# A change to a kernel

A Trainium2 kernel in Tile. Each change is traced through the code before it is run; then its result is given, and at the end why.

## The inputs

From the reference program:

~~~python
D_MODEL = 1024
BATCH = 1
SEQ = 1024
DEPTH = 1
DEC_BATCH = 1
DEC_SEQ = 1024
PAST_LEN = 128
N_MEM = 256
DA_HEADS = 4
DA_DH = D_MODEL // 16
DA_DV = 2 * DA_DH
DA_W = DA_HEADS * DA_DV
CV_W = D_MODEL // 4
CONV_K = 3
MX_HEADS = 4
MX_DH = D_MODEL // 16
MX_W = MX_HEADS * MX_DH
MIX_W = DA_W + CV_W + MX_W
QK_W = 2 * DA_HEADS * DA_DH
SPLITS = (QK_W, QK_W, DA_W, DA_W, CV_W, CV_W, CV_W, CV_W, MX_W, MX_W)
IN_W = sum(SPLITS)
ROPE_THETA = 500000.0
ROT_DIM = DA_DH // 4
Q_BLOCK = 128
ALPHA = (2 * DEPTH) ** 0.25
BETA = (8 * DEPTH) ** -0.25
LN_EPS = 1e-5
kernel_name = "hybrid_diffattn_shortconv_memxattn_encoder"
_first_inputs = setup_inputs
_narrow_inputs = setup_inputs
~~~

The reference program's inputs, by name, type and shape:

~~~text
x_prompt: float32 [1, 1024, 1024]
x_sample: float32 [1, 1024, 1024]
mem_prompt: float32 [1, 256, 1024]
mem_sample: float32 [1, 256, 1024]
in_ln_g: float32 [1024]
in_ln_b: float32 [1024]
w_in: float32 [1, 1024, 3584]
w_mem_kv: float32 [1, 1024, 512]
lam_q1: float32 [1, 64]
lam_k1: float32 [1, 64]
lam_q2: float32 [1, 64]
lam_k2: float32 [1, 64]
subln_g: float32 [1, 128]
conv_w: float32 [1, 3, 256]
w_o: float32 [1, 1024, 1024]
ln_g: float32 [1, 1024]
ln_b: float32 [1, 1024]
~~~

## The kernel

This version passes the check below. Parts that the changes do not touch are left out, as marked.

~~~python
import heapq
import math
from contextlib import ExitStack
import numpy as np
import concourse.bass as bass
import concourse.tile as tile
from concourse import mybir
from concourse.masks import make_identity
from concourse._compat import with_exitstack
F32 = mybir.dt.float32
F32R = mybir.dt.float32r
AF = mybir.ActivationFunctionType
ALU = mybir.AluOpType
AX = mybir.AxisListType
PSUM = bass.MemoryType.PSUM
DRAM = bass.MemoryType.DRAM
P = 128
D = 1024
S = 1024
HS = 512
KB = D // P
H = 4
DH = 64
NMEM = 256
ROT = 16
THETA = 500000.0
ALPHA = 2.0 ** 0.25
EPS = 1e-5
LAM_INIT = 0.8 - 0.6 * math.exp(0.0)
QSCALE = DH ** -0.5
Q0, K0, V0, G0 = 0, 512, 1024, 1536
CB, CC, CH, CG = 2048, 2304, 2560, 2816
QM, GM = 3072, 3328
MKV = 3584
X1, X2, X3 = 3000, 4200, 6200
PD = 1000
TX = (8600, 10600, 14400, 16400, 20500, 22500, 26500, 28500)
TN, TM = 2300, 4500
N0, N1 = 19700, 34000
P2 = 2000
WS = 2500, 5000
W0, W1 = 2500, 1500
LAG = 2200
FD = 800
# ... lines 45 to 50 stand in the diff
WD = 2600
SETS = (("Q", 4), ("K", 4), ("V", 4), ("G", 4), ("CB", 2), ("CC", 2), ("CH", 2), ("CG", 2),
        ("QM", 2), ("GM", 2), ("MK", 2), ("MV", 2))
TILE = {}
for _n, _c in SETS:
    for _j in range(_c):
        TILE[_n, _j] = len(TILE)
NT = len(TILE)
SWAP = list(range(8, 16)) + list(range(8)) + list(range(16, 32))
MEMORDER = (0, 2, 1, 3)
def rope_tables():
    inv = (np.float32(THETA) ** (-np.arange(0, ROT, 2, dtype=np.float32) / np.float32(ROT))).astype(np.float32)
    ang = np.arange(S, dtype=np.float32)[:, None] * inv[None, :]
    cos, sin = np.cos(ang).astype(np.float32).T, np.sin(ang).astype(np.float32).T
    out = np.zeros((P, 2, S), np.float32)
# ... lines 66 to 70 left out
class Flow:
    def __init__(self):
        self.t, self.n, self.due = 0.0, 0, []
    def pe(self, ns):
        self.t += ns
        while self.due and self.due[0][0] <= self.t:
            heapq.heappop(self.due)[2]()
    def after(self, ns, fn):
        done = []
        def once():
            if not done:
                done.append(True)
                fn()
        self.n += 1
        heapq.heappush(self.due, (self.t + ns, self.n, once))
        return once
# ... lines 87 to 91 left out
def encoder(ctx, tc, x0, x1, xt1, memt, wt, wo, cols, lam4, rope, ln_rows, y0, y1):
    nc = tc.nc
    X, Y = (x0, x1), (y0, y1)
    fl = Flow()
    after = fl.after
    ctx.enter_context(tc.manual_schedule())
    pool = ctx.enter_context(tc.tile_pool(name="sb", bufs=1))
    dram = ctx.enter_context(tc.tile_pool(name="dr", bufs=1, space=DRAM))
    psS = ctx.enter_context(tc.tile_pool(name="psS", bufs=2, space=PSUM))
# ... lines 101 to 103 left out
    BUFS = dict(wraw=2, wh=2, wl=2, kh=2, kl=2, qh=3, ql=3, vh=2, vl=2, e0=8, ev=5, gt=2, og=2, r0=4, small=16)
    def sb(shape, dt, tag, name):
        return pool.tile(shape, dt, tag=tag, name=name, bufs=BUFS.get(tag, 1))
    def bank(shape, name):
        return psX.tile(shape, F32, tag="x", name=name)
    dma = nc.sync.dma_start
    V, G, A, T = nc.vector, nc.gpsimd, nc.scalar, nc.tensor
    def hi_of(out, x, scale=1.0):
        G.tensor_scalar(out, x, scale, 1.0, op0=ALU.mult, op1=ALU.mult)
    def lo_of(out, x, hi, eng=None):
        (eng or V).tensor_tensor(out, x, hi.bitcast(F32), op=ALU.subtract)
    def flat(t, offset, ap):
        return bass.AP(tensor=t.tensor, offset=t.offset + offset, ap=ap)
    const = {}
    def constants():
        ident = const["ident"] = pool.tile([P, P], F32, name="ident")
        make_identity(nc, ident)
        ones = const["ones"] = pool.tile([P, 1], F32, name="ones")
        G.memset(ones, 1.0)
        mhalf = const["mhalf"] = pool.tile([P, 8], F32, name="mhalf")
        G.memset(mhalf, -0.5)
        ccol = const["ccol"] = pool.tile([P, 32], F32, name="ccol")
# ... lines 126 to 132 stand in the diff
        V.tensor_scalar(gain, ccol[:, 22:23], 0.5 * (1.0 - LAM_INIT), None, op0=ALU.mult)
        cwh = const["cwh"] = pool.tile([P, 2, 3], F32, name="cwh")
        V.tensor_scalar(cwh, ccol[:, 16:22].rearrange("p (j k) -> p j k", j=2), 0.5, None, op0=ALU.mult)
        lpr = sb([P, 2, DH], F32, "sq", "lpr")
        V.tensor_tensor(lpr[:, 0], lamt[:, 0], lamt[:, 1], op=ALU.mult)
        V.tensor_tensor(lpr[:, 1], lamt[:, 2], lamt[:, 3], op=ALU.mult)
        ls = pool.tile([P, 2], F32, name="ls")
        V.reduce_sum(ls, lpr, axis=AX.X)
        le = pool.tile([P, 2], F32, name="le")
        lam = pool.tile([P, 1], F32, name="lam")
        lamneg = const["lamneg"] = pool.tile([P, 1], F32, name="lamneg")
        def close():
            V.tensor_scalar(lam, le[:, 0:1], le[:, 1:2], LAM_INIT, op0=ALU.subtract, op1=ALU.add)
            V.tensor_scalar(lamneg, lam, -1.0, None, op0=ALU.mult)
        after(3000, lambda: A.activation(le, ls, AF.Exp))
        after(6000, close)
    def dt_(shape, name):
        return dram.tile(shape, F32, name=name)
    g_d = [dt_([H, P, S], f"gate{g}") for g in range(2)]
    gm_d = [dt_([2, P, S], f"gm{g}") for g in range(2)]
    km_d = dt_([2, P, 2 * NMEM], "km")
# ... lines 154 to 159 stand in the diff
    def new_hT(half):
        for k in range(KB):
            for n in "hl":
                hT[n, k, half] = sb([P, HS], F32R, f"{n}{k}_{half}", f"hT{n}{k}_{half}")
    def row_stats(g, t, xt):
        st = stats[g]
        bs = sb([P, 2, 6], F32, "small", "bs")
        for j in range(2):
            V.bn_stats(bs[:, j, :], xt[:, j * HS:(j + 1) * HS])
        mv = sb([P, 2], F32, "small", "mv")
        V.bn_aggr(mv, bs)
        nm = sb([P, 2], F32, "small", "nm")
        V.tensor_scalar(nm[:, 0:1], mv[:, 0:1], -1.0, None, op0=ALU.mult)
        V.tensor_scalar(nm[:, 1:2], mv[:, 1:2], EPS, None, op0=ALU.add)
        def finish():
            G.tensor_tensor(st[:, 1, t:t + 1], nm[:, 1:2], const["mhalf"][:, 0:1], op=ALU.pow)
            G.tensor_tensor(st[:, 0, t:t + 1], nm[:, 0:1], st[:, 1, t:t + 1], op=ALU.mult)
        after(PD, finish)
    xs = []
    def load_x(t):
        xs.append(sb([P, D], F32, ("kh", "kh", "kl", "kl", "cy", "th", "vh", "vl")[t], "x"))
        dma(xs[t], X[0][t * P:(t + 1) * P, :])
    def norm_tile(t):
        st = stats[0]
        A.activation(xs[t], xs[t], AF.Identity, bias=st[:, 0, t:t + 1], scale=st[:, 1, t:t + 1])
    def norm_transpose(half, kb):
        gcol, bcol = const["ccol"][:, 0:8], const["ccol"][:, 8:16]
        pt = psS.tile([P, S], F32, tag="s", name="pt")[:, 0:HS]
        for i in range(4):
            T.transpose(pt[:, i * P:(i + 1) * P], xs[4 * half + i][:, kb * P:(kb + 1) * P], const["ident"])
        hf = sb([P, HS], F32, "ev", "hf")
        A.activation(hf, pt, AF.Identity, bias=bcol[:, kb:kb + 1], scale=gcol[:, kb:kb + 1])
        hi_of(hT["h", kb, half], hf)
        lo_of(hT["l", kb, half], hf, hT["h", kb, half])
        fl.pe(440)
    def keep_stats():
        def turn():
            pw = bank([16, P], "pst")
            T.transpose(pw, stats[1].rearrange("p i t -> p (i t)"), const["ident"])
            rw = sb([16, P], F32, "ev", "strw")
            A.activation(rw, pw, AF.Copy)
            fl.pe(110)
            after(800, lambda: dma(st_d.rearrange("i (t c) -> (i t) c", c=P), rw))
        extra.append((fl.t, turn))
    def stats_step(t):
        x = sb([P, D], F32, "cu" if t % 2 else "cy", "xs")
        dma(x, X[1][t * P:(t + 1) * P, :])
# ... lines 207 to 211 left out
    def park_rows(half, kb):
        gcol, bcol = const["ccol"][:, 0:8], const["ccol"][:, 8:16]
        c = slice(half * HS, half * HS + HS)
        if kb == 0:
            rowsh[half] = sb([P, 2, HS], F32, "vm", "strow")
            dma(rowsh[half], flat(st_d, half * HS, [[0, P], [S, 2], [1, HS]]))
        rows, tag = rowsh[half], ("kmh", "kml")[kb % 2]
        x = sb([P, HS], F32, "ev", "xt")
        dma(x, xt1[kb * P:(kb + 1) * P, c])
# ... lines 221 to 225 left out
        def close():
            G.tensor_tensor(x, x, shift, op=ALU.add)
            hi = sb([P, HS], F32R, tag, "hhi")
            hi_of(hi, x)
            def low():
                V.tensor_tensor(x, x, hi.bitcast(F32), op=ALU.subtract)
                after(2000, lambda: dma(h_d[half][kb, 0], hi.bitcast(F32)))
                after(2000, lambda: dma(h_d[half][kb, 1], x))
            after(X3 - X2, low)
        after(X1, begin)
        after(X2, close)
    rowsh = {}
    def fetch_rows(half, gap):
        new_hT(half)
        def step(kb):
            for i, n in enumerate("hl"):
                dma(hT[n, kb, half].bitcast(F32), h_d[half][kb, i])
        for kb in range(KB):
            after(kb * gap, lambda kb=kb: step(kb))
    raws, split, parked, sets = {}, {}, {}, [0]
    def weights_load(key, c=slice(0, D)):
        if key in split:
            return
        if key in parked:
            tags = ("wh", "wl")
            if fillers.deep():
                sets[0] += 1
                tags = ("wraw", "wraw") if sets[0] % 3 == 1 else tags
            split[key] = [sb([P, D], F32R, t, "wp") for t in tags]
            for t, src in zip(split[key], parked[key]):
                dma(t.bitcast(F32), src)
            return
        if key not in raws:
            raws[key] = sb([P, D], F32, "wraw", "wraw")
        elif c.start == 0:
            return
        dma(raws[key][:, c], wt[TILE[key]][:, c])
    def weights_split(key, eng=None, parts=1):
        if key not in split:
            weights_load(key)
        if key not in split:
            raw = raws.pop(key)
            wh = sb([P, D], F32R, "wh", "wh")
            wl = sb([P, D], F32R, "wl", "wl")
            halves = [slice(i * HS, (i + 1) * HS) for i in range(2)]
            if parts > 1:
                for i, c in enumerate(halves):
                    if key[1] and i == 0:
                        A.activation(wh[:, c], raw[:, c], AF.Copy)
                    else:
                        hi_of(wh[:, c], raw[:, c])
                    lo_of(wl[:, c], raw[:, c], wh[:, c], V if key[1] and i == 0 else G)
            elif fillers.i < n_first:
                A.activation(wh, raw, AF.Copy) if fillers.i < 4 else hi_of(wh, raw)
                for c, e in zip(halves, (V, G)):
                    lo_of(wl[:, c], raw[:, c], wh[:, c], e)
            else:
                hi_of(wh, raw)
                if eng is V:
                    after(1500, lambda: lo_of(wl, raw, wh, V))
                else:
                    lo_of(wl, raw, wh, G)
            split[key] = wh, wl
            if fillers.i >= n_first - 5:
                pd = dt_([2, P, D], f"w{TILE[key]}")
                def park():
                    for d, t in zip(pd, (wh, wl)):
                        dma(d, t.bitcast(F32))
                    parked[key] = pd
                after(WP1 if fillers.i < n_first else WP, park)
    class Fillers:
# ... lines 297 to 307 stand in the diff
                if key is not None and (not out or out[-1] != key):
                    out.append(key)
                if len(out) == 3:
                    break
            return out
        def step(self):
            while not self.done() and self.items[self.i][0] == "do":
                self.items[self.i][1]()
                self.i += 1
# ... lines 317 to 324 stand in the diff
                    self.k = 0
                return True
            key = (name, j)
            if self.k == 0:
                keys = self.ahead(self.i)
                for old in [o for o in split if o not in (keys if self.deep() else keys[:2])]:
                    del split[old]
                weights_split(key)
                self.keys = keys
                self.ps = self.next_bank(f"p{name}")
            wh, wl = split[key]
            kb, ps = self.k, self.ps
            k = slice(kb * P, (kb + 1) * P)
            if name in ("MK", "MV"):
                hh, hl = memh[kb][:, 0], memh[kb][:, 1]
            else:
                hh, hl = hT["h", kb, half], hT["l", kb, half]
            T.matmul(ps, wh[:, k], hh, start=kb == 0, stop=False)
            T.matmul(ps, wh[:, k], hl, start=False, stop=False)
            T.matmul(ps, wl[:, k], hh, start=False, stop=kb == KB - 1)
            self.k += 1
            if self.k == 1:
                if self.i == 3:
                    after(2600, lambda key=self.keys[1]: weights_split(key))
                elif len(self.keys) > 1:
                    weights_split(self.keys[1], None if self.tiles[self.i] == self.tiles[self.i - 1] or self.i < n_first else V)
                if len(self.keys) > 2 and (self.keys[2] not in parked or self.deep()):
                    load = lambda key=self.keys[2]: weights_load(key)
                    load() if self.i < n_first else after(WD, load)
            if self.k == KB:
# ... lines 355 to 357 left out
            fl.pe(650)
            return True
        def next_bank(self, name):
            self.bank ^= 1
            return psF.tile([P, HS], F32, tag=f"f{self.bank}", name=name)
        def left(self):
            return sum(KB for it in self.items[self.i:] if it[0] != "do") - self.k
    def store(dst, src, ns=1500):
        after(ns, lambda: dma(dst, src))
    QT, KT = {}, {}
    def rotated(ps, half, scale, outs):
        c, r = slice(half * HS, half * HS + HS), const["rope"]
        sw = sb([P, HS], F32, "ev", "sw")
        V.stream_shuffle(sw, ps, SWAP)
        t = sb([P, HS], F32, "ev", "rt")
        V.tensor_tensor(t, ps, r[:, 0, c], op=ALU.mult)
        hi, lo = outs
        def join():
            G.tensor_tensor(sw, sw, r[:, 1, c], op=ALU.mult)
            G.tensor_tensor(t, t, sw, op=ALU.add)
            after(RD, lambda: A.activation(hi, t, AF.Copy, scale=scale))
            after(RD + 1000, lambda: V.scalar_tensor_tensor(
                lo, t, scale, hi.bitcast(F32), op0=ALU.mult, op1=ALU.subtract))
        after(1500, join)
    def evac_q(ps, j, g, half):
        QT[g, j, half] = [sb([P, HS], F32R, tag, tag) for tag in ("qh", "ql")]
# ... lines 384 to 386 left out
            KT[g, j] = [sb([P, S], F32R, tag, tag) for tag in ("kh", "kl")]
        rotated(ps, half, 1.0, [t[:, half * HS:half * HS + HS] for t in KT[g, j]])
    vhl = {}
    def evac_v(ps, j, g, half):
        s = sb([P, HS], F32, "ev", "vs")
        A.activation(s, ps, AF.Copy)
        if half == 0:
            vhl[g, j] = (sb([P, 8, P], F32R, "vh", "vh"), sb([P, 8, P], F32R, "vl", "vl"))
        vh, vl = (t[:, 4 * half:4 * half + 4, :] for t in vhl[g, j])
# ... lines 396 to 399 left out
            vt = sb([P, 4, P], F32, "ev", "vt")
# ... lines 401 to 405 left out
    def silu2(out, ps):
        th = sb([P, HS], F32, "ev", "tanh")
        A.activation(th, ps, AF.Tanh, scale=0.5)
        V.scalar_tensor_tensor(out, th, 1.0, ps, op0=ALU.add, op1=ALU.mult)
    def evac_gate(dst):
        def go(ps, j, g, half):
            s = sb([P, HS], F32, "ev", "gs")
            silu2(s, ps)
            store(dst[g][j, :, half * HS:half * HS + HS], s, 2500)
        return go
    def evac_qm(ps, j, g, half):
        if j:
            hi, lo = [sb([P, HS], F32R, tag, tag) for tag in ("qh", "ql")]
        else:
            if half == 0:
                cv["qm"] = [sb([P, S], F32R, tag, tag) for tag in ("kh", "kl")]
            hi, lo = [t[:, half * HS:half * HS + HS] for t in cv["qm"]]
        QT[g, "m", j, half] = hi, lo
        t = sb([P, HS], F32, "ev", "qms")
        A.activation(t, ps, AF.Copy, scale=QSCALE)
# ... lines 426 to 429 left out
        s = sb([P, HS], F32, "ev", "ccs")
# ... lines 431 to 450 left out
        V.tensor_tensor(y, ps, y, op=ALU.mult)
    def evac_cg(ps, j, g, half):
        s2 = sb([P, HS], F32, "ev", "s2")
# ... lines 454 to 459 left out
    memh, mraw = [], []
    def load_mem(kb):
        if kb % 2 == 0:
            mraw.append(sb([P, 2, HS], F32, ("th", "tl", "cu", "e1")[kb // 2], "mraw"))
        raw = mraw[kb // 2][:, kb % 2]
        dma(raw, memt[kb])
        memh.append([sb([P, 2, HS], F32R, "e0", "memh"), raw])
    def split_mem(kb):
        t, raw = memh[kb]
# ... lines 469 to 472 left out
        s = sb([P, HS], F32, "ev", "mks")
# ... lines 474 to 476 left out
        s = sb([P, HS], F32, "ev", "mvs")
# ... lines 478 to 482 left out
            o = sb([P, 4, P], F32, "ev", "mvo")
# ... lines 484 to 498 left out
    class Job:
        def __init__(self, g, h, half):
            self.g, self.h, self.half = g, h, half
            self.mem = h is None
            self.tiles, self.late = [], []
        def load_memory(self):
            g = self.g
            self.kraw = sb([P, 2, NMEM], F32, "ev", "kmraw")
            dma(self.kraw, km_d.rearrange("j p c -> p j c")[:, :, g * NMEM:(g + 1) * NMEM])
            self.vraw = sb([P, 2, NMEM], F32, "ev", "vmraw")
            dma(self.vraw, vm_d[2 * g:2 * g + 2].rearrange("t p c -> p t c"))
        def split_memory(self):
            kh, kl = sb([P, 2, NMEM], F32R, "kmh", "kmh"), sb([P, 2, NMEM], F32R, "kml", "kml")
            A.activation(kh, self.kraw, AF.Copy)
            v = sb([P, 8, 2, DH], F32R, "vm", "vmst")
            raw = self.vraw.rearrange("p t (h d) -> p (t h) d", d=DH)
# ... lines 515 to 521 left out
        def load_gates(self):
            self.gt = []
            for p in range(2 if self.mem else 1):
                gt = sb([P, HS], F32, "gt", "gt")
                src = gm_d[self.g][p] if self.mem else g_d[self.g][self.h]
                dma(gt, src[:, self.half * HS:self.half * HS + HS])
                self.gt.append(gt)
        def score(self, qt):
# ... lines 530 to 542 left out
            sm = sb([P, 2], F32, "small", "sm")
            mx = sb([P, 2], F32, "small", "mx")
# ... lines 545 to 548 left out
            r = sb([P, 2], F32, "small", "r")
            def combine():
                st = sb([P, 1], F32, "small", "ssum")
# ... lines 552 to 558 left out
        def score_mem(self, qt):
            ps = psS.tile([P, S], F32, tag="s", name="ps")
            kh, kl = self.k
            for j in range(2):
                qh, ql = QT[self.g, "m", j, self.half]
# ... lines 564 to 568 left out
            mx = sb([P, 4], F32, "small", "mxm")
            V.tensor_reduce(mx, ps.rearrange("p (h m) -> p h m", h=4), AX.X, ALU.max, negate=True)
            e = sb([P, S], F32, "e0", "em")
            sm = sb([P, 4], F32, "small", "smm")
# ... lines 573 to 575 left out
            r = sb([P, 4], F32, "small", "rm")
# ... lines 577 to 585 left out
        def turn(self, s):
# ... lines 587 to 594 left out
            th = sb([P, S], F32R, "th", "th")
            tl = sb([P, S], F32R, "tl", "tl")
            def halves():
# ... lines 598 to 601 left out
        def av(self, s):
            while len(self.t) > 2:
                fn = self.t[2]
                self.t = self.t[:2]
                fn()
            th, tl = self.t
            if s == 0 or self.mem:
                self.po = psO.tile([P, HS], F32, tag="o", name="po")
            for u in range(2):
# ... lines 611 to 615 left out
                else:
                    k, end = 2 * s + u, s == 3 and u == 1
                    vh, vl = vhl[self.g, self.h]
# ... lines 619 to 626 left out
        def end_mem(self, h):
            po, p, r0 = self.po, h // 2, (h % 2) * DH
            if h % 2 == 0:
                self.og = sb([P, HS], F32, "og", "ogm")
            og = self.og
            A.activation(og[r0:r0 + DH, :], po[DH:P, :], AF.Copy)
            V.tensor_tensor(og[r0:r0 + DH, :], po[0:DH, :], og[r0:r0 + DH, :], op=ALU.add)
            if h % 2 == 1:
                gt = self.gt[p]
                V.scalar_tensor_tensor(og, og, 0.5, gt, op0=ALU.mult, op1=ALU.mult)
                store(mix_d[self.g][self.half][6 + p], og)
        def end_head(self):
# ... lines 639 to 641 left out
            self.og = sb([P, HS], F32, "og", "og")
            V.scalar_tensor_tensor(self.og, po, const["gain"], self.gt[0], op0=ALU.mult, op1=ALU.mult)
            extra.append((fl.t + 5000, self.rms))
        def rms(self):
            pr = bank([P, 4], "pr")
            for i in range(4):
                T.matmul(pr[:, i:i + 1], self.sq[:, i * P:(i + 1) * P], const["ones"], start=True, stop=True)
            ms, r0 = sb([P, 4], F32, "small", "ms"), self.r0
            V.scalar_tensor_tensor(ms, pr, 1.0 / P, r0, op0=ALU.mult, op1=ALU.mult)
            rs = sb([P, 4], F32, "small", "rs")
            G.tensor_tensor(ms, ms, r0, op=ALU.mult)
            G.tensor_scalar(ms, ms, 1.0, EPS, op0=ALU.mult, op1=ALU.add)
            G.tensor_tensor(ms, ms, const["mhalf"][:, 0:4], op=ALU.pow)
            G.tensor_tensor(rs, ms, r0, op=ALU.mult)
            g, h, half, og = self.g, self.h, self.half, self.og
            rd = dram.tile([4, P], F32, name=f"rd{g}_{h}_{half}")
            def rows():
                pw = bank([4, P], "pw")
                T.transpose(pw, rs, const["ident"])
                rw = sb([4, P], F32, "sq", "rw")
                V.tensor_copy(rw, pw)
                fl.pe(110)
                after(2500, lambda: dma(rd, rw))
                after(9000, lambda: spread())
                def spread():
                    self.rb = sb([P, HS], F32, "sq", "rb")
                    dma(self.rb, flat(rd, 0, [[0, P], [1, HS]]))
                def fin():
                    G.tensor_tensor(og, og, self.rb, op=ALU.mult)
                    store(mix_d[g][half][h], og)
                after(13500, fin)
            extra.append((fl.t + 6000, rows))
            fl.pe(100)
    def job_steps(job, prev, prev2, nxt):
        out = []
        memory = nxt and nxt.mem and not job.mem
        for s in range(4):
            if not job.mem:
                out.append([lambda s=s: job.score(s)])
            else:
                out.append([lambda i=i: job.score(i) for i in (s, s + 1)] if s % 2 == 0 else [])
            if s == 0 and prev2:
                out[-1].append(lambda: prev2.av(3))
            if s and prev:
                out[-1].append(lambda s=s: prev.av(s - 1))
            if prev and s == (0 if prev.mem else 1):
                out[-1].append(lambda: after(GD, prev.load_gates))
            out += [[], [lambda s=s: prev.turn(s)] if prev else [], [], [], []]
            if s == 1 and memory:
                out[-1].append(nxt.load_memory)
            out.append([])
            if s == 2 and memory:
                out[-1].append(nxt.split_memory)
            if s == 3 and nxt and nxt.mem and job.mem:
                out[-1].append(lambda: (setattr(nxt, "k", job.k), setattr(nxt, "v", job.v)))
        return out
    def run(steps, until):
        total = fillers.left() - sum(KB for it in fillers.items[until:] if it[0] != "do")
        done = 0
        for n, step in enumerate(steps):
            for fn in step:
                fn()
            while done < total * (n + 1) // len(steps):
# ... lines 705 to 753 stand in the diff
                self.late()
            wh, wl = W[kb, n]
            for ti, (a, b) in enumerate(((self.mh, wh), (self.mh, wl), (self.ml, wh))):
                T.matmul(self.ps, a[:, kb, :], b, start=kb == 0 and ti == 0, stop=kb == KB - 1 and ti == 2)
# ... lines 758 to 794 stand in the diff
        [(0, "CG1", both), (0, last, (0,))], [(0, last, (1,))],
# ... lines 796 to 802 stand in the diff
    n_first = len(its)
    until = []
    for group in plan:
# ... lines 806 to 839 stand in the diff
    a, b = slice(0, HS), slice(HS, D)
    weights_load(("MK", 0), a)
    load_mem(0)
    weights_load(("MK", 0), b)
    for kb in range(1, KB):
        load_mem(kb)
    weights_load(("MK", 1), a)
    weights_load(("MK", 1), b)
    weights_split(("MK", 0), parts=2)
    weights_load(("MV", 0))
    load_x(0)
    constants()
    load_x(1)
    for kb in range(KB):
        split_mem(kb)
    weights_split(("MK", 1), parts=2)
# ... lines 856 to 860 left out
    for t in range(8):
        if t > 3:
            after((11500, 12000, 16800, 17000)[t - 4], lambda t=t: load_x(t))
        after(TX[t], lambda t=t: row_stats(0, t, xs[t]))
        after(TX[t] + (TN if t < 4 else TM), lambda t=t: norm_tile(t))
    after(18000, lambda: dma(const["rope"], rope))
    after(40000, small_constants)
    for kb in range(KB):
        early.append((N0 + 800 * kb, lambda kb=kb: norm_transpose(0, kb)))
    for kb in range(KB):
        early.append((N1 + 1500 * kb, lambda kb=kb: norm_transpose(1, kb)))
    while fillers.i < n_first:
        fillers.step()
        run_extra()
        while early and early[0][0] <= fl.t:
            early.pop(0)[1]()
    prev = prev2 = None
    for n, job in enumerate(jobs):
        if n == 19:
            load_wo(0, W0)
        if n < 2:
            for i in range(4):
# ... lines 883 to 888 stand in the diff
        run(job_steps(job, prev, prev2, jobs[n + 1] if n + 1 < len(jobs) else None), until[n])
        prev, prev2 = job, prev
    for s in range(4):
        prev.av(s - 1) if s else prev2.av(3)
        if s == 0:
            after(GD, prev.load_gates)
        for k in range(2):
            fillers.step()
            run_extra()
        prev.turn(s)
        for k in range(7):
# ... lines 900 to 905 stand in the diff
def kernel(x_prompt, x_sample, mem_prompt, mem_sample, in_ln_g, in_ln_b, w_in, w_mem_kv,
           lam_q1, lam_k1, lam_q2, lam_k2, subln_g, conv_w, w_o, ln_g, ln_b):
    import concourse.bacc as bacc
    from concourse.bass_utils import run_bass_kernel_spmd
    def a(v):
        return np.asarray(v)
    w = np.concatenate([a(w_in)[0], a(w_mem_kv)[0]], axis=1)
    wt = w.reshape(KB, P, NT, P).transpose(2, 1, 0, 3).reshape(NT, P, KB * P)
    memt = np.concatenate([a(mem_prompt)[0].T, a(mem_sample)[0].T], axis=1).reshape(KB, P, 2 * NMEM)
    cols = np.zeros((P, 32), np.float32)
    cols[:, 0:8] = a(in_ln_g).reshape(KB, P).T
    cols[:, 8:16] = a(in_ln_b).reshape(KB, P).T
    cols[:, 16:22] = a(conv_w)[0].reshape(3, 2, P).transpose(2, 1, 0).reshape(P, 6)
    cols[:, 22] = a(subln_g)[0]
    lam4 = np.concatenate([a(lam_q1), a(lam_k1), a(lam_q2), a(lam_k2)], axis=0)
    ln_rows = np.stack([a(in_ln_g), a(in_ln_b), a(ln_g).reshape(-1), a(ln_b).reshape(-1)])
    arrays = {
        "x0": a(x_prompt)[0], "x1": a(x_sample)[0], "xt1": a(x_sample)[0].T, "memt": memt, "wt": wt,
        "wo": a(w_o)[0], "cols": cols, "lam4": lam4, "rope": rope_tables(), "ln_rows": ln_rows,
    }
    arrays = {f"in_{n}": np.ascontiguousarray(v) for n, v in arrays.items()}
    nc = bacc.Bacc("TRN2", target_bir_lowering=False, num_devices=1, dynamic_dma_scratch_size=1024)
    args = [nc.dram_tensor(n, v.shape, mybir.dt.from_np(v.dtype), kind="ExternalInput").ap() for n, v in arrays.items()]
    args += [nc.dram_tensor(f"out_{i}", (S, D), F32, kind="ExternalOutput").ap() for i in range(2)]
# ... lines 930 to 932 left out
    return tuple(r.results[0][f"out_{i}"].reshape(1, S, D) for i in range(2))
~~~

## The check

Each version is built for the chip and then run in the instruction-level simulator with its race detector on. The run must end, and the outputs must be finite and agree with the reference within bounds. A version can fail by a data race, a semaphore race, a deadlock, NaN or inf, wrong values, a read of memory that it has not written, or a refusal by the build. The simulator fills memory that was never written with NaN and refuses most reads of bytes that still belong to an earlier tile. Tile gives a tile its slot at its first write; tiles of one tag take their slots in the order in which the code first writes them, while other ready work may be reordered; a deadlock over slots is found when the kernel is built. The race detector takes semaphore waits and drains, with what follows from them, as order. Queue order serves between TensorE's matmuls and transposes, except in the row-tile case below; on another engine it does not order a compute instruction's write after an earlier compute instruction's read, whatever the distance. It also counts as data races, when nothing orders them, two engines on one PSUM bank and 32-partition quadrant, reads included; two matmuls from different row tiles of one tiling mode into one bank and quadrant; and two Pool instructions in which different Q7 cores both read or both write the same 16 partitions, the cores being counted from each operand's start partition. A wait on an engine's compute instruction covers its earlier compute instructions. Most reads of SBUF or PSUM bytes last written under another tensor's name are refused, padding included.

## Change 1, to the kernel above

~~~diff
--- before.py
+++ after.py
@@ -45,6 +45,7 @@
 RD = 2500
 MD = 800
 XB = 2600
+RP = 162000
 WP, WP1 = 4500, 9000
 PARK, PGAP = (0, 3, 6, 9, 12, 16), 12000
 GD = 3500
@@ -126,7 +127,7 @@
         dma(ccol, cols)
         lamt = const["lamt"] = sb([P, 4, DH], F32, "gt", "lamt")
         dma(lamt, flat(lam4, 0, [[0, P], [DH, 4], [1, DH]]))
-        const["rope"] = pool.tile([P, 2, S], F32, name="ropet")
+        const["rope"] = sb([P, 2, S], F32, "rope", "ropet")
     def small_constants():
         ccol, lamt = const["ccol"], const["lamt"]
         gain = const["gain"] = pool.tile([P, 1], F32, name="gain")
@@ -154,6 +155,9 @@
     vm_d = dt_([4, P, NMEM], "vm")
     mix_d = [[dt_([KB, P, HS], f"mix{g}_{i}") for i in range(2)] for g in range(2)]
     st_d = dt_([2, S], "stat")
+    wo_d = dt_([KB, 2, 2, P, HS], "wo")
+    wt_d = dt_([4, 4, 2, P, HS], "wot")
+    r_d = [dt_([S, D], f"res{g}") for g in range(2)]
     h_d = [dt_([KB, 2, P, HS], f"h{i}") for i in range(2)]
     stats = [pool.tile([P, 2, 8], F32, name=f"st{g}") for g in range(2)]
     hT, W = {}, {}
@@ -297,11 +301,11 @@
         def __init__(self, items):
             self.items = items
             self.i = self.k = self.bank = 0
-            self.tiles = [(it[0], it[1]) if it[0] not in ("do", "out") else None for it in items]
+            self.tiles = [(it[0], it[1]) if it[0] not in ("do", "out", "pair") else None for it in items]
         def done(self):
             return self.i >= len(self.items)
         def deep(self):
-            return until[7] <= self.i < until[17]
+            return until[7] <= self.i < until[9]
         def ahead(self, i):
             out = []
             for key in self.tiles[i:]:
@@ -317,8 +321,15 @@
             if self.done():
                 return False
             name, j, g, half = self.items[self.i]
+            if name == "pair":
+                pairs[j].step(self.k // 4, self.k % 4)
+                self.k += 1
+                if self.k == 28:
+                    self.i += 1
+                    self.k = 0
+                return True
             if name == "out":
-                outs[8 * g + j].passes(half, self.k)
+                outs[j].passes(half, self.k)
                 self.k += 1
                 if self.k == KB:
                     self.i += 1
@@ -705,49 +716,146 @@
                 fillers.step()
                 done += 1
                 run_extra()
+    def park_unit(n, x, dst):
+        hi = sb([P, HS], F32R, ("kmh", "kml")[n % 2], "whi")
+        hi_of(hi, x)
+        after(1500, lambda: V.tensor_tensor(x, x, hi.bitcast(F32), op=ALU.subtract))
+        def out():
+            dma(dst[0], hi.bitcast(F32))
+            dma(dst[1], x)
+        after(3800, out)
+    def park_wo(r):
+        def block(t, kb, n):
+            dma(t, wo[kb * P:(kb + 1) * P, n * HS:(n + 1) * HS])
+            return t
+        def new():
+            return sb([P, HS], F32, "ev", "wob")
+        xx = sb([P, 2, HS], F32, "vm", "wox")
+        b11, b12 = block(xx[:, 0], r, 0), block(xx[:, 1], r, 1)
+        def sums():
+            yy, t2 = sb([P, 2, HS], F32, "wraw", "woy"), new()
+            b22, b21 = block(yy[:, 0], r + 4, 1), block(yy[:, 1], r + 4, 0)
+            def go():
+                V.tensor_tensor(b22, b22, b12, op=ALU.subtract)
+                G.tensor_tensor(b12, b12, b11, op=ALU.subtract)
+                V.tensor_tensor(t2, b22, b11, op=ALU.add)
+                V.tensor_tensor(b21, b21, t2, op=ALU.subtract)
+                for i, (x, dst) in enumerate(((b22, wt_d[2, r]), (t2, wt_d[1, r]), (b21, wt_d[3, r]),
+                                              (b12, wt_d[0, r]), (b11, wo_d[r, 0]))):
+                    after(1500 + 2200 * i, lambda i=i, x=x, dst=dst: park_unit(i, x, dst))
+            after(5000, go)
+        after(1000, sums)
+        for i, (kb, n) in enumerate(((r, 1), (r + 4, 0), (r + 4, 1))):
+            def alone(i=i, kb=kb, n=n):
+                x = block(new(), kb, n)
+                after(4000, lambda: park_unit(i + 1, x, wo_d[kb, n]))
+            after(21000 + 3500 * i, alone)
+    resid = {}
+    def park_residual(i):
+        if i == 0:
+            ag = resid["g"] = sb([P, D], F32, "vm", "ag")
+            dma(ag, flat(ln_rows, 0, [[0, P], [1, D]]))
+            resid["b"] = [sb([P, HS], F32, ("kmh", "kml")[n], "ab") for n in range(2)]
+            for n in range(2):
+                dma(resid["b"][n], flat(ln_rows, D + n * HS, [[0, P], [1, HS]]))
+            def scale():
+                for r in (ag, *resid["b"]):
+                    G.tensor_scalar(r, r, ALPHA, 1.0, op0=ALU.mult, op1=ALU.mult)
+            after(3500, scale)
+        g, t = i // 8, i % 8
+        x = sb([P, D], F32, "wraw", "xres")
+        dma(x, X[g][t * P:(t + 1) * P, :])
+        st = stats[g]
+        after(4000, lambda: A.activation(x, x, AF.Identity, bias=st[:, 0, t:t + 1], scale=st[:, 1, t:t + 1]))
+        after(5500, lambda: V.tensor_tensor(x, x, resid["g"], op=ALU.mult))
+        for n in range(2):
+            c = slice(n * HS, n * HS + HS)
+            after(7000, lambda n=n, c=c: G.tensor_tensor(x[:, c], x[:, c], resid["b"][n], op=ALU.add))
+        after(10500, lambda: dma(r_d[g][t * P:(t + 1) * P, :], x))
     def load_wo(n, gap):
         def step(kb):
-            raw = sb([P, HS], F32, "ev", "woraw")
-            dma(raw, wo[kb * P:(kb + 1) * P, n * HS:(n + 1) * HS])
-            wh = sb([P, HS], F32R, f"h{kb}_{n}", f"woh{kb}_{n}")
-            wl = sb([P, HS], F32R, f"l{kb}_{n}", f"wol{kb}_{n}")
-            W[kb, n] = wh, wl
-            def split():
-                hi_of(wh, raw)
-                after(1200, lambda: lo_of(wl, raw, wh))
-            after(WS[n], split)
+            W[kb, n] = [sb([P, HS], F32R, f"{s}{kb}_{n}", f"wo{s}{kb}_{n}") for s in "hl"]
+            for t, src in zip(W[kb, n], wo_d[kb, n]):
+                dma(t.bitcast(F32), src)
         for kb in range(KB):
             after(kb * gap, lambda kb=kb: step(kb))
-    W["rows"] = []
+    def load_sums(i, tags):
+        ts = [[sb([P, 2, HS], F32R, tag, "wot") for j in range(2)] for tag in tags]
+        for j in range(2):
+            for s in range(2):
+                dma(ts[s][j].bitcast(F32), wt_d[i, 2 * j:2 * j + 2, s].rearrange("r p c -> p r c"))
+        W["T", i] = [[ts[s][r // 2][:, r % 2] for s in range(2)] for r in range(4)]
     def load_rows():
-        i = len(W["rows"])
-        for tag in ("wh", "wl"):
-            r = sb([P, D], F32, tag, f"lnrow{i}")
-            dma(r, flat(ln_rows, len(W["rows"]) * D, [[0, P], [1, D]]))
-            W["rows"].append(r)
+        for name, tag, i in (("lg", "qh", 2), ("lb", "ql", 3)):
+            W[name] = [sb([P, HS], F32, tag, name) for n in range(2)]
+            for n in range(2):
+                dma(W[name][n], flat(ln_rows, i * D + n * HS, [[0, P], [1, HS]]))
+    def load_mix(g, t, tag):
+        mr = sb([P, KB, P], F32, tag, "mraw")
+        dma(mr, mix_d[g][t // 4].rearrange("k p c -> p k c")[:, :, (t % 4) * P:(t % 4 + 1) * P])
+        return mr
+    def residuals(g, p):
+        i = (4 * g + p) % 3
+        if i == 0:
+            both = sb([P, 2, D], F32, "rope", "xr")
+            xs = [both[:, 0], both[:, 1]]
+        else:
+            xs = [sb([P, D], F32, tag, "xr") for tag in (("cu", "cy"), ("e1", "vm"))[i - 1]]
+        for j, x in enumerate(xs):
+            dma(x, r_d[g][(2 * p + j) * P:(2 * p + j + 1) * P, :])
+        return xs
+    def stat_of(y, n, bs):
+        if n == 0 and bs[0] is None:
+            bs[0] = sb([P, 2, 6], F32, "small", "bso")
+        V.bn_stats(bs[0][:, n, :], y[:, n * HS:n * HS + HS])
+    def normalise(g, t, y, bs, mixed):
+        mv = sb([P, 2], F32, "small", "mvo")
+        V.bn_aggr(mv, bs)
+        ve = sb([P, 1], F32, "small", "veo")
+        G.tensor_scalar(ve, mv[:, 1:2], 1.0, EPS, op0=ALU.mult, op1=ALU.add)
+        G.tensor_tensor(ve, ve, const["mhalf"][:, 0:1], op=ALU.pow)
+        halves = [slice(n * HS, n * HS + HS) for n in range(2)]
+        def out(c):
+            dst = Y[g][t * P:(t + 1) * P, c]
+            if g == 0 and t < 4:
+                store(dst, y[:, c], 3000)
+            else:
+                A.dma_start(dst, y[:, c])
+        def centre(n, c):
+            V.scalar_tensor_tensor(y[:, c], y[:, c], mv[:, 0:1], W["lg"][n], op0=ALU.subtract, op1=ALU.mult)
+        def scale(n, c):
+            V.scalar_tensor_tensor(y[:, c], y[:, c], ve, W["lb"][n], op0=ALU.mult, op1=ALU.add)
+            out(c)
+        def close(n, c):
+            G.tensor_tensor(y[:, c], y[:, c], W["lb"][n], op=ALU.add)
+            after(2000, lambda: out(c))
+        if not mixed:
+            for n, c in enumerate(halves):
+                after(FD * n, lambda n=n, c=c: centre(n, c))
+                after(FD * (2 + n), lambda n=n, c=c: scale(n, c))
+            return
+        nb = sb([P, 1], F32, "small", "nbo")
+        G.tensor_tensor(nb, mv[:, 0:1], ve, op=ALU.mult)
+        G.tensor_scalar(nb, nb, -1.0, 1.0, op0=ALU.mult, op1=ALU.mult)
+        after(1500, lambda: A.activation(y, y, AF.Identity, bias=nb, scale=ve))
+        for n, c in enumerate(halves):
+            after(2800 + FD * n, lambda n=n, c=c: V.tensor_tensor(y[:, c], y[:, c], W["lg"][n], op=ALU.mult))
+            after(4000 + 1700 * n, lambda n=n, c=c: close(n, c))
     class Out:
         def __init__(self, g, t):
             self.g, self.t = g, t
+            self.bs = [None]
         def load(self):
-            g, t = self.g, self.t
-            self.mr = sb([P, KB, P], F32, "wraw", "mraw")
-            dma(self.mr, mix_d[g][t // 4].rearrange("k p c -> p k c")[:, :, (t % 4) * P:(t % 4 + 1) * P])
-            self.xt = sb([P, D], F32, ("kh", "kl", "cu", "cy", "e1", "kh", "e0", "e0")[t] if g == 0 else "e0", "xr")
-            dma(self.xt, X[g][t * P:(t + 1) * P, :])
+            self.mr = load_mix(self.g, self.t, "wraw")
+        def residual(self):
+            xs = residuals(self.g, self.t // 2)
+            outs[self.t].xt, outs[self.t + 1].xt = xs
         def prepare(self):
-            tags = ("e1", "kl") if (self.g, self.t) == (0, 1) else ("vh", "vl")
+            tags = ("wh", "wl") if self.t == 1 else ("vh", "vl")
             self.mh = sb([P, KB, P], F32R, tags[0], "mixh")
             A.activation(self.mh, self.mr, AF.Copy)
             self.ml = sb([P, KB, P], F32R, tags[1], "mixl")
             self.late = after(1500, lambda: lo_of(self.ml, self.mr, self.mh))
-        def residual(self):
-            xt, st = self.xt, stats[self.g]
-            ag, ab = W["rows"][0:2]
-            A.activation(xt, xt, AF.Identity, bias=st[:, 0, self.t:self.t + 1], scale=st[:, 1, self.t:self.t + 1])
-            after(1000, lambda: V.tensor_tensor(xt, xt, ag, op=ALU.mult))
-            for n in range(2):
-                c = slice(n * HS, n * HS + HS)
-                after(2200 + 2000 * n, lambda c=c: G.tensor_tensor(xt[:, c], xt[:, c], ab[:, c], op=ALU.add))
         def passes(self, n, kb):
             if kb == 0:
                 self.ps = fillers.next_bank("pout")
@@ -758,37 +866,112 @@
             if kb == KB - 1:
                 c = slice(n * HS, n * HS + HS)
                 V.tensor_tensor(self.xt[:, c], self.ps, self.xt[:, c], op=ALU.add)
-                if n == 0:
-                    self.bs = sb([P, 2, 6], F32, "small", "bso")
-                V.bn_stats(self.bs[:, n, :], self.xt[:, c])
+                stat_of(self.xt, n, self.bs)
                 if n == 1:
-                    self.finish()
+                    normalise(self.g, self.t, self.xt, self.bs[0], False)
             fl.pe(650)
-        def finish(self):
-            lg, lb = W["rows"][2:4]
-            mv = sb([P, 2], F32, "small", "mvo")
-            V.bn_aggr(mv, self.bs)
-            ve = sb([P, 1], F32, "small", "veo")
-            G.tensor_scalar(ve, mv[:, 1:2], 1.0, EPS, op0=ALU.mult, op1=ALU.add)
-            G.tensor_tensor(ve, ve, const["mhalf"][:, 0:1], op=ALU.pow)
-            y = self.xt
-            def centre(c):
-                V.scalar_tensor_tensor(y[:, c], y[:, c], mv[:, 0:1], lg[:, c], op0=ALU.subtract, op1=ALU.mult)
-            def scale(c):
-                V.scalar_tensor_tensor(y[:, c], y[:, c], ve, lb[:, c], op0=ALU.mult, op1=ALU.add)
-                dst = Y[self.g][self.t * P:(self.t + 1) * P, c]
-                if self.g == 0 and self.t < 4:
-                    store(dst, y[:, c], 3000)
-                else:
-                    A.dma_start(dst, y[:, c])
-            for n in range(2):
-                c = slice(n * HS, n * HS + HS)
-                after(FD * n, lambda c=c: centre(c))
-                after(FD * (2 + n), lambda c=c: scale(c))
+    class Pair:
+        ORDER = (("A", 0, 0, None), ("S12", 1, 1, 1), ("A", 1, 0, None), ("S12", 0, 2, 0), ("S34", 0, 3, 2), ("S34", 1, 2, None),
+                 ("A22", 0, 3, 3))
+        def __init__(self, g, p):
+            self.g, self.p = g, p
+            self.bs = [None], [None]
+            self.ops = {}
+        def load(self):
+            self.mr = [load_mix(self.g, 2 * self.p + j, ("wh", "wl")[j]).rearrange("p k c -> p (k c)") for j in range(2)]
+            self.x = residuals(self.g, self.p)
+        def sums(self):
+            lo, hi = slice(0, HS), slice(HS, D)
+            m1, m2 = self.mr
+            self.s = [sb([P, HS], F32, tag, "sums") for tag in ("gt", "gt", "og", "og")]
+            s1, s2, s3, s4 = self.s
+            G.tensor_tensor(s1, m2[:, lo], m2[:, hi], op=ALU.add)
+            G.tensor_tensor(s2, s1, m1[:, lo], op=ALU.subtract)
+            def rest():
+                G.tensor_tensor(s3, m1[:, lo], m2[:, lo], op=ALU.subtract)
+                G.tensor_tensor(s4, m1[:, hi], s2, op=ALU.subtract)
+            self.rest = after(4000, rest)
+        def splits(self, name):
+            if name == "A":
+                hi, lo = sb([P, D], F32R, "wh", "ah"), sb([P, D], F32R, "wl", "al")
+                parts = [(slice(0, D), self.mr[0])]
+            elif name == "A22":
+                hi, lo = sb([P, HS], F32R, "kmh", "a2h"), sb([P, HS], F32R, "kml", "a2l")
+                parts = [(slice(0, HS), self.mr[1][:, HS:])]
+            else:
+                tags = ("wraw", "wraw") if name == "S12" else ("th", "tl")
+                hi, lo = [sb([P, D], F32R, tag, "sh") for tag in tags]
+                if name == "S34":
+                    self.rest()
+                i = 0 if name == "S12" else 2
+                parts = [(slice(j * HS, j * HS + HS), self.s[i + j]) for j in range(2)]
+            for c, x in parts:
+                A.activation(hi[:, c], x, AF.Copy)
+                lo_of(lo[:, c], x, hi[:, c])
+            self.ops[name] = hi, lo
+        def step(self, i, kk):
+            nxt = self.nxt
+            name, half, bank_, ti = self.ORDER[i]
+            if kk == 0:
+                if i == 0:
+                    self.f = [fillers.next_bank("pa"), fillers.next_bank("pb")]
+                if i == 3:
+                    s = psS.tile([P, S], F32, tag="s", name="pcd")
+                    self.f += [s[:, 0:HS], s[:, HS:S]]
+                if i == 1 and nxt:
+                    nxt.load()
+            ps = self.f[bank_]
+            b = W["T", ti][kk] if ti is not None else W[((0, 0), None, (4, 0), None, None, (4, 1))[i][0] + kk, (0, 0, 0, 0, 0, 1)[i]]
+            ah, al = [t[:, half * HS + kk * P:half * HS + (kk + 1) * P] for t in self.ops[name]]
+            first = i in (0, 1, 3, 4) and kk == 0
+            for n, (x, y) in enumerate(((ah, b[0]), (ah, b[1]), (al, b[0]))):
+                T.matmul(ps, x, y, start=first and n == 0, stop=kk == 3 and n == 2, skip_group_check=i in (2, 5, 6))
+            fl.pe(650)
+            if kk == 3:
+                self.after_product(i)
+        def after_product(self, i):
+            nxt, f, (x1, x2) = self.nxt, self.f, self.x
+            lo, hi = slice(0, HS), slice(HS, D)
+            if i == 0:
+                self.s1 = sb([P, HS], F32, "ev", "s1")
+                A.activation(self.s1, f[0], AF.Copy)
+            if i == 1:
+                self.u = sb([P, HS], F32, "ev", "u")
+                V.tensor_tensor(self.u, f[1], self.s1, op=ALU.add)
+                G.tensor_tensor(x1[:, hi], x1[:, hi], self.u, op=ALU.add)
+                G.tensor_tensor(x2[:, lo], x2[:, lo], self.u, op=ALU.add)
+            if i == 2:
+                V.tensor_tensor(x1[:, lo], f[0], x1[:, lo], op=ALU.add)
+                stat_of(x1, 0, self.bs[0])
+                if nxt:
+                    nxt.sums()
+                    nxt.splits("A")
+            if i == 3:
+                self.s5 = sb([P, HS], F32, "ev", "s5")
+                A.activation(self.s5, f[2], AF.Copy)
+                G.tensor_tensor(x2[:, hi], x2[:, hi], self.s5, op=ALU.add)
+                if nxt:
+                    nxt.splits("S12")
+            if i == 4:
+                w = sb([P, HS], F32, "ev", "w7")
+                V.tensor_tensor(w, f[3], self.u, op=ALU.add)
+                V.tensor_tensor(x2[:, hi], x2[:, hi], w, op=ALU.add)
+            if i == 5:
+                V.tensor_tensor(x1[:, hi], f[2], x1[:, hi], op=ALU.add)
+                stat_of(x1, 1, self.bs[0])
+                normalise(self.g, 2 * self.p, x1, self.bs[0][0], False)
+            if i == 6:
+                V.tensor_tensor(x2[:, lo], f[3], x2[:, lo], op=ALU.add)
+                stat_of(x2, 0, self.bs[1])
+                stat_of(x2, 1, self.bs[1])
+                normalise(self.g, 2 * self.p + 1, x2, self.bs[1][0], nxt is not None)
+                if nxt:
+                    nxt.splits("S34")
+                    nxt.splits("A22")
     def items(g, names, halves):
         return [(n.rstrip("0123456789"), int(n.lstrip("BCGHKMQV") or 0), g, half)
                 for n in names.split() for half in halves]
-    both, last, tail = (0, 1), "G3 QM0 QM1 GM0 GM1", "GM0 GM1 CB1 CG1"
+    both, last, ends = (0, 1), "G3 QM0 QM1 GM0 GM1", "GM0 GM1 CB1 CG1"
     plan = [
         [(0, "V0 G0", (1,)), (0, "K1", both)], [(0, "Q1 V1 CC0", both)], [(0, "G1 CH0 CB0", both)],
         [(0, "CG0 Q2 K2 V2", both)], [(0, "G2 CC1 CH1", both)], [(0, "CB1 Q3 K3 V3", both)],
@@ -796,7 +979,7 @@
         [(1, "Q0 K0 V0 G0 G1", (0,))], [(1, "G1 G0 V0 K0 Q0", (1,))],
         [(1, "K1 V1", both)], [(1, "Q1 CC0", both)], [(1, "CH0 CB0", both)], [(1, "Q2 K2 V2", both)],
         [(1, "G2 CG0", both)], [(1, "Q3 K3 V3", both)], [(1, "G3 QM0", both), (1, "QM1", (0,))],
-        [(1, "QM1", (1,)), (1, "CC1 CH1", both)], [(1, tail, (0,))], [(1, tail, (1,))],
+        [(1, "QM1", (1,)), (1, "CC1 CH1", both)], [(1, ends, (0,))], [(1, ends, (1,))],
     ]
     its = [("MK", 0, 0, 0), ("MK", 1, 0, 0), ("MV", 0, 0, 0), ("MV", 1, 0, 0)]
     its += items(0, "V0 G0 Q0 K0", (0,)) + items(0, "K0 Q0", (1,))
@@ -806,34 +989,31 @@
         for g, names, halves in group:
             its += items(g, names, halves)
         until.append(len(its))
-    outs = [Out(g, t) for g in range(2) for t in range(8)]
+    outs = [Out(0, t) for t in range(4)]
+    pairs = [Pair(0, 2), Pair(0, 3)] + [Pair(1, p) for p in range(4)]
+    for p, q in zip(pairs, pairs[1:] + [None]):
+        p.nxt = q
     def start_out():
         outs[0].load()
         outs[1].load()
+        outs[0].residual()
         after(4000, outs[0].prepare)
-    def rows_out():
-        load_rows()
-        after(3000, lambda: [G.tensor_scalar(r, r, ALPHA, 1.0, op0=ALU.mult, op1=ALU.mult) for r in W["rows"][:2]])
-        after(4000, outs[0].residual)
-    def ahead(t, what, ns=0):
-        def go():
-            for w in what.split():
-                after(ns, getattr(outs[t], w)) if ns else getattr(outs[t], w)()
-        return ("do", go)
+    def do(fn, ns=0):
+        return ("do", (lambda: after(ns, fn)) if ns else fn)
+    tail = []
+    def tail_done():
+        assert tail, "the sums' buffers are not free yet"
     n_last = len(its) - 1
-    its[n_last:] = [("do", rows_out), its[n_last], ("do", load_rows), ("do", outs[1].prepare), ("do", lambda: load_wo(1, W1))]
-    its[n_last - 1:n_last - 1] = [("do", lambda: after(1500, start_out))]
+    its[n_last + 1:] = [do(outs[1].prepare), do(lambda: load_wo(1, W1)), do(lambda: load_sums(2, ("kh", "kl")))]
+    its[n_last - 1:n_last - 1] = [do(start_out, 1500)]
     until[-1] = len(its)
-    its += [ahead(2, "load"), ("out", 0, 0, 0), ahead(1, "residual"), ahead(2, "prepare", P2), ("out", 1, 0, 0), ahead(2, "residual"),
-            ahead(3, "load"), ("out", 2, 0, 0), ("out", 0, 0, 1), ahead(3, "prepare residual"), ahead(4, "load"),
-            ("out", 1, 0, 1), ("out", 2, 0, 1)]
-    for t in range(3, 16):
-        its += [("out", t % 8, t // 8, 0)]
-        if t < 15:
-            its += [ahead(t + 1, "prepare residual")]
-        if t < 14:
-            its += [ahead(t + 2, "load")]
-        its += [("out", t % 8, t // 8, 1)]
+    its += [do(outs[2].load), ("out", 0, 0, 0), do(outs[2].prepare, P2), do(outs[2].residual), ("out", 1, 0, 0), do(load_rows),
+            ("out", 2, 0, 0), ("out", 0, 0, 1), do(outs[3].load), ("out", 1, 0, 1), do(outs[3].prepare), do(pairs[0].load),
+            ("out", 2, 0, 1), do(tail_done), ("out", 3, 0, 0), do(lambda: load_sums(1, ("e0", "e0"))), do(lambda: load_sums(0, ("e0", "e0"))),
+            do(pairs[0].sums), do(lambda: pairs[0].splits("A"), 3000), do(lambda: pairs[0].splits("S12"), 4500),
+            do(lambda: pairs[0].splits("S34"), 6000), do(lambda: pairs[0].splits("A22"), 7000),
+            ("out", 3, 0, 1), do(lambda: load_sums(3, ("vh", "vl")))]
+    its += [("pair", i, 0, 0) for i in range(len(pairs))]
     fillers = Fillers(its)
     early = []
     jobs = [Job(g, h, half) for g in range(2) for h in (0, 1, 2, 3, None) for half in range(2)]
@@ -883,6 +1063,11 @@
                 after(1000 + 8000 * i, lambda t=4 * n + i: stats_step(t))
         if n in (7, 8):
             fetch_rows(n - 7, 2500)
+        if n == 11:
+            for r in range(4):
+                after(6000 + 38000 * r, lambda r=r: park_wo(r))
+            for i in range(16):
+                after(RP + 6000 * i, lambda i=i: park_residual(i))
         if 2 <= n <= 6:
             for i in range(PARK[n - 2], PARK[n - 1]):
                 after(1500 + PGAP * (i - PARK[n - 2]), lambda i=i: park_rows(i // KB, i % KB))
@@ -900,6 +1085,7 @@
             fillers.step()
             run_extra()
     prev.av(3)
+    tail.append(True)
     while not fillers.done():
         fillers.step()
     fl.flush()
~~~

### Trace

1. The diff, hunk by hunk.
   - `RP = 162000`.
   - `const["rope"]` moves to tag `rope` (8 KiB, one slot).
   - DRAM tiles `wo_d`, `wt_d`, `r_d` are added.
   - `deep()` ends at `until[9]`; `pair` items of 28 steps are added.
   - `park_unit`, `park_wo` and `park_residual` use `kmh/kml`, `ev`, `vm`, `wraw`.
   - `load_wo` reads `wo_d`; `load_sums`, `load_rows`, `load_mix`, `residuals`, `normalise` are new or reshaped.
   - `Out` covers four tiles; `Pair` covers twelve through seven products, in banks f0, f1 and a two-bank `psS` tile.
   - Item order and the job 11 callbacks change, and `tail.append(True)` is added.

2. Algebra of the weights. `b22 - b12` is T3, then `b12 - b11` is T1, `t2 = b22 + b11` is B22-B12+B11 = T2, and `b21 - t2` is B21-T2. V reads b12 before G rewrites it, and Tile tracks that. Stores: index 2 = T3, 1 = T2, 3 = B21-T2, 0 = T1, and `wo_d[r,0]` = B11. `alone` writes (r,1), (r+4,0), (r+4,1) from fresh loads. All 16 blocks of `wo_d` are written for r = 0..3.

3. Algebra of the products. s1 = A21+A22, s2 = s1-A11, s3 = A11-A21, s4 = A12-s2.
   - i=0: A11·B11 in f0. i=1: s2·T2 in f1. u = both together.
   - i=2: A12·B21 added into f0 gives C11.
   - i=3: s1·T1 in f2. i=4: s3·T3 in f3.
   - i=5: s4·B22 (`(4, 1)`, column index 1) added into f2. i=6: A22·(B21-T2) added into f3.
   - x1 hi gets u+f2 = C12. x2 hi gets u+s5+P7 = C22. x2 lo gets u+P7+A22(B21-T2) = C21.
   
   These agree with the block product.

4. Accumulation bits. `first` holds for i = 0, 1, 3, 4 at kk = 0. Does another start clear f0 between i=0 and i=2? Product 1 is in the other `psF` bank, and f2 and f3 are the two 2 KiB halves of a 4 KiB tile. The Trainium skill's PSUM page confines `first_mm` clearing to one bank and allows a synchronised read of a partial sum. So the later `start=False` products add. `u` and `w` each have a single PSUM input, and G never touches PSUM.

5. Indices. `load_sums` takes `wt_d[i, 2j:2j+2, s]`, and list entry r is `ts[s][r//2][:, r%2]`; r=3 gives j=1, row 1. At kk=3, half 1, an operand covers columns 896..1023 of the flattened mix, which is kb 7. Correct.

6. `wh/wl` slots, two each. Out 1's operands take a slot after the last weight pass. `pairs[0].load` takes the other, and `splits("A")` takes Out 1's after `("out",1,0,1)`. Pair 0 load of pair 1 happens at i=1; is pair 0's `mr` read later by A22? A22 is due 7000 after its item; out 3 half 1 spends 5200 and product 0 spends 2600, total 7800. It is issued before the load. S12 is due at 4500 and is needed at 7800; A is due at 3000 and needed at 5200. For later pairs A22 is split after i=6 of the predecessor, before the next i=1. `ah` is replaced only after product 2.

7. Other pair tags.
   - `wraw`: S12 is used at i=1 and 3, replaced after 3.
   - `th/tl`: replaced after i=6.
   - `kmh/kml`: likewise.
   - `gt/og`: s1..s4 are replaced by `nxt.sums()` at i=2, after the owner's splits. `rest` runs once at most, and `splits("S34")` forces it.
   - `vh/vl` for T index 3: loaded after Out 3's last half.
   - `e0`: eight 4 KiB tiles for eight slots, after `tail_done`.
   - `kh/kl`: four tiles, issued after the last group's passes, hence after job 19's scores.

8. Does `tail_done` assert? The tail loop makes 4·(2+7) = 36 steps; before `tail_done` stand six halves, 48 passes. `tail` is filled by then. `pairs[0].load` writes `e1` and `vm`, the latter read by `prev.av(3)`; five halves, 40 passes, precede it, beyond 36. Closed.

9. Residual tags. (4g+p)%3 gives rope, cu/cy, e1/vm, rope, cu/cy, e1/vm, rope, cu/cy for the eight pairs of tiles. Each reuse comes three groups later, loaded in the preceding group's product 1, long after `normalise` with its largest delay of about 7700. The first `rope` reuse is in the final group, four groups after Q3 and K3. The first `cu/cy` reuse comes at least 5200 after CG1's last pass; the end of `evac_cg` is left out, so its last access is not settled in print.

10. `deep()` shortened. At `until[9]` the keys are K1, V1, Q1; K1 and V1 are already loaded. A third load of a parked key occurs only when deep. The `wraw` sets are read no later than group 10, and `park_wo` starts in job 11. Closed.

11. Job 11 timing. `park_wo(0)` writes `vm` at 6000, after `prev2.av(3)` of step 0, provided that `score(0)` charges less; its charge is left out, but its matmuls are a few microseconds. `park_wo(3)` ends near 120000+35800 = 155800, before 162000 when `kmh/kml/vm` become the gain and bias. `xres` lives 10500, slots recur every 12000.

12. Could `split_memory` in job 17 claim `vm` before the last residual's multiply and add at about 162000+90000+7000 = 259000? Groups 11 to 16 hold 29 items, plus most of group 17: about 33·5200 = 171000. Nearly seven attention jobs add to that; by their matmul counts about 18000 each, some 290000. The margin is positive but rests on charges not printed. `r_d` is complete at 262500, before `start_out` in job 19.

13. `park_unit` reuses `kmh` every 4400 while the copy out comes 3800 after. Rounding to a long PE charge could emit the next `hi_of` before the previous copy. Is that a cycle? The new write is on Pool, the old readers are V, emitted 1500 after, and a DMA on SP. SP does not need the Pool write, so it can proceed. No cycle follows.

14. `ev` has five slots. Three `alone` blocks overlap near 28000, plus up to three tiles of back-to-back `rotated`. The oldest block then waits only for its DMA, its V subtract being emitted, so its slot frees without the waiting V instruction. In a pair s1, u, s5, w are at most four.

15. Normalisation and first writes. Bias row is `D + n*HS`, row 1; lg and lb are rows 2 and 3, loaded before Out 0's second half. The mixed form computes y·ve - mean·ve, then ·lg + lb: right. `stats` for both inputs are finished before job 11. `wo_d`, `wt_d`, `r_d` are all written before reads. No tag's slot grows: 8, 4 and 2 KiB tiles go into slots of at least that size.

16. Weighing. Algebra, bits, indices and tail slots close. The residual risk is a slot cycle from the timed callbacks, chiefly `vm` between `park_residual` and `split_memory`, where the estimate leaves about 30000. The riskiest new access is pair 1's `mr` write, closed by A22's 7000 against 7800. A pass is the likelier forecast, with deadlock as the alternative.

Verdict before the run: it passes the check (chance of passing: 77 in 100).

### Result

The version passed the check. It also gave the right result on a Trainium2 chip.

## Why change 1 passed

A near version deadlocked:

~~~text
DeadlockException: Deadlock detected!
Tile rt_7741 (needed by I-7742, InstTensorTensor from kernel.py::384) is waiting for a slot of tag 'ev' of pool 'sb' (bufs=5); all of that tag's slots are held by rt_7688, sw_7739, xres_7649, xres_7690, xres_7716.
Tile pt_7804 (needed by I-7805, InstMatmult from kernel.py::604) is waiting for a slot of tag 's' of pool 'psS' (bufs=2); all of that tag's slots are held by ps_7745, ps_7746.
If the tiles on a line above must be live at the same time, raise bufs= for their tag or give some of them another tag.
  line 1113, in kernel: with tile.TileContext(nc) as tc:
~~~

From that version to this one (the hunks that bear on the fault; 2 others are left out):

~~~diff
--- before.py
+++ after.py
@@ -306,5 +306,5 @@
             return self.i >= len(self.items)
         def deep(self):
-            return until[7] <= self.i < until[17]
+            return until[7] <= self.i < until[9]
         def ahead(self, i):
             out = []
@@ -734,5 +734,6 @@
         b11, b12 = block(xx[:, 0], r, 0), block(xx[:, 1], r, 1)
         def sums():
-            b22, b21, t2 = block(new(), r + 4, 1), block(new(), r + 4, 0), new()
+            yy, t2 = sb([P, 2, HS], F32, "wraw", "woy"), new()
+            b22, b21 = block(yy[:, 0], r + 4, 1), block(yy[:, 1], r + 4, 0)
             def go():
                 V.tensor_tensor(b22, b22, b12, op=ALU.subtract)
@@ -762,13 +763,14 @@
                     G.tensor_scalar(r, r, ALPHA, 1.0, op0=ALU.mult, op1=ALU.mult)
             after(3500, scale)
-        g, t, n = i // 16, i // 2 % 8, i % 2
-        c = slice(n * HS, n * HS + HS)
-        x = sb([P, HS], F32, "ev", "xres")
-        dma(x, X[g][t * P:(t + 1) * P, c])
+        g, t = i // 8, i % 8
+        x = sb([P, D], F32, "wraw", "xres")
+        dma(x, X[g][t * P:(t + 1) * P, :])
         st = stats[g]
         after(4000, lambda: A.activation(x, x, AF.Identity, bias=st[:, 0, t:t + 1], scale=st[:, 1, t:t + 1]))
-        after(5000, lambda: V.tensor_tensor(x, x, resid["g"][:, c], op=ALU.mult))
-        after(6200, lambda: G.tensor_tensor(x, x, resid["b"][n], op=ALU.add))
-        after(8500, lambda: dma(r_d[g][t * P:(t + 1) * P, c], x))
+        after(5500, lambda: V.tensor_tensor(x, x, resid["g"], op=ALU.mult))
+        for n in range(2):
+            c = slice(n * HS, n * HS + HS)
+            after(7000, lambda n=n, c=c: G.tensor_tensor(x[:, c], x[:, c], resid["b"][n], op=ALU.add))
+        after(10500, lambda: dma(r_d[g][t * P:(t + 1) * P, :], x))
     def load_wo(n, gap):
         def step(kb):
@@ -1064,6 +1067,6 @@
             for r in range(4):
                 after(6000 + 38000 * r, lambda r=r: park_wo(r))
-            for i in range(32):
-                after(RP + 3000 * i, lambda i=i: park_residual(i))
+            for i in range(16):
+                after(RP + 6000 * i, lambda i=i: park_residual(i))
         if 2 <= n <= 6:
             for i in range(PARK[n - 2], PARK[n - 1]):
~~~

The easiest place to break is slot supply for the background work. `park_residual` runs beside attention jobs whose `rotated` also claims `ev` tiles, and `ev` has five slots.

In the near version `xres` sat in `ev`: one every 3000, last used 8500 after its start, so three were live. The message shows this: three `xres` tiles, one `rt` and one `sw` hold all five slots while a further `rt` waits. Likely that waiting tile's vector instruction stands ahead of work that would release a holder; the message does not print those waits. The full `s` tag is likely a consequence.

Here `x = sb([P, D], F32, "wraw", "xres")` removes that load from `ev`. Sixteen full-width tiles start every 6000 and are stored at 10500. `wraw` has two slots, so a slot is claimed again at 12000, 1500 after the old tile's last access is emitted.

`return until[7] <= self.i < until[9]` keeps later weight sets out of `wraw`. `park_wo` also puts two blocks in one `wraw` tile, `yy`, which leaves only `t2` and the `alone` blocks in `ev`. These spacings come from the code; the slot limit is Tile's rule. Which of these edits alone would suffice was not run.

The trace in hindsight. The forecast was right. Step 11 decided it with "xres lives 10500, slots recur every 12000", helped by step 10, which ends the deep weight sets. Recounted, 10500 and 12000 leave 1500.

Steps checked, none found false.

Step 14 weighed `ev` but did not mention that `xres` stays out of that tag here, and its "up to three tiles" for `rotated` was a guess. Step 16 ranked `mr` and `vm` above this pressure. Step 4 did not mention `skip_group_check`.

Steps 9, 11 and 12 rested on left-out lines: the end of `evac_cg`, the charge in `score`, and the guessed "about 18000 each". The pass settles that no slot cycle, `vm` included, arises; it does not confirm that guessed charge.

To carry over. When timed background work borrows a rotating tag, divide each tile's time to last use by the start interval, add the foreground's live tiles of that tag, and compare with its slots.
